# A change to a kernel

A Trainium2 kernel in Tile. Each change is traced through the code before it is run; then its result is given, and at the end why.

## The inputs

From the reference program:

~~~python
D_MODEL = 1024
BATCH = 1
SEQ = 128
DEPTH = 2
DEC_BATCH = 1
DEC_SEQ = 512
PAST_LEN = 256
GRID_W = 64
HEAD_DIM = 64
A_HEADS = 8
A_KV_HEADS = 2
A_REP = A_HEADS // A_KV_HEADS
A_WIDTH = A_HEADS * HEAD_DIM
A_KV_WIDTH = A_KV_HEADS * HEAD_DIM
Q_BLOCK = 128
ROPE_THETA = 10000.0
B_HEADS = 4
B_DK = 32
B_DV = 64
B_QK_WIDTH = B_HEADS * B_DK
B_WIDTH = B_HEADS * B_DV
GATE_RANK = 16
GATE_TAU = 16.0
C_HEADS = 4
C_DK = 64
C_DV = 64
C_QK_WIDTH = C_HEADS * C_DK
C_WIDTH = C_HEADS * C_DV
CONV_WIDTH = 5
CONV_CH = 2 * C_QK_WIDTH + C_WIDTH
CHUNK = 64
N_DIR = 2
MIX_WIDTH = A_WIDTH + B_WIDTH + C_WIDTH
D_FF = -(-(8 * D_MODEL) // (3 * 256)) * 256
PROJ_SIZES = (A_WIDTH, A_KV_WIDTH, A_KV_WIDTH,
              B_QK_WIDTH, B_QK_WIDTH, B_WIDTH, B_WIDTH, N_DIR * GATE_RANK,
              C_QK_WIDTH, C_QK_WIDTH, C_WIDTH, C_WIDTH, N_DIR * C_HEADS, N_DIR * C_HEADS)
PROJ_WIDTH = sum(PROJ_SIZES)
EPS = 1e-6
kernel_name = 'hybrid_dit_gqa_gla_deltanet_step'
def setup_inputs(seed: int = 0) -> dict:
    key = jax.random.key(seed)
    ks = jax.random.split(key, 26)
    f32 = jnp.float32
    def nrm(k, shape, s):
        return jax.random.normal(k, shape, f32) * s
    dt = jnp.exp(jax.random.uniform(ks[18], (DEPTH, N_DIR, C_HEADS), f32,
                                    math.log(1e-3), math.log(1e-1)))
    return {
        'x_prompt': nrm(ks[0], (BATCH, SEQ, D_MODEL), 1.0),
        'x_sample': nrm(ks[1], (DEC_BATCH, DEC_SEQ, D_MODEL), 1.0),
        'cache_k': nrm(ks[3], (DEC_BATCH, DEPTH, PAST_LEN, A_KV_HEADS, HEAD_DIM), 1.0),
        'cache_v': nrm(ks[4], (DEC_BATCH, DEPTH, PAST_LEN, A_KV_HEADS, HEAD_DIM), 1.0),
        'state_gla': nrm(ks[5], (DEC_BATCH, DEPTH, N_DIR, B_HEADS, B_DK, B_DV), 0.3),
        'state_delta': nrm(ks[6], (DEC_BATCH, DEPTH, N_DIR, C_HEADS, C_DK, C_DV), 0.3),
        'c': nrm(ks[2], (DEC_BATCH, D_MODEL), 1.0),
        'c_ctx': nrm(ks[7], (D_MODEL,), 1.0),
        'w_mod': nrm(ks[8], (DEPTH, D_MODEL, 6 * D_MODEL), D_MODEL ** -0.5),
        'b_mod': nrm(ks[9], (DEPTH, 6 * D_MODEL), 0.02),
        'norm_gains': 1.0 + nrm(ks[10], (DEPTH, 4, D_MODEL), 0.05),
        'w_in': nrm(ks[11], (DEPTH, D_MODEL, PROJ_WIDTH), D_MODEL ** -0.5),
        'qk_gain': 1.0 + nrm(ks[12], (DEPTH, 2, HEAD_DIM), 0.05),
        'w_gla_gate': nrm(ks[13], (DEPTH, N_DIR, GATE_RANK, B_QK_WIDTH), GATE_RANK ** -0.5),
        'b_gla_gate': nrm(ks[14], (DEPTH, N_DIR, B_QK_WIDTH), 0.1),
        'gla_norm': 1.0 + nrm(ks[15], (DEPTH, B_DV), 0.05),
        'conv_w': nrm(ks[16], (DEPTH, CONV_WIDTH, CONV_CH), CONV_WIDTH ** -0.5),
        'a_log': jnp.log(jax.random.uniform(ks[17], (DEPTH, N_DIR, C_HEADS), f32, 1.0, 16.0)),
        'dt_bias': dt + jnp.log(-jnp.expm1(-dt)),
        'delta_norm': 1.0 + nrm(ks[19], (DEPTH, C_DV), 0.05),
        'w_out': nrm(ks[20], (DEPTH, MIX_WIDTH, D_MODEL), MIX_WIDTH ** -0.5),
        'w_gate': nrm(ks[21], (DEPTH, D_MODEL, D_FF), D_MODEL ** -0.5),
        'w_up': nrm(ks[22], (DEPTH, D_MODEL, D_FF), D_MODEL ** -0.5),
        'w_down': nrm(ks[23], (DEPTH, D_FF, D_MODEL), D_FF ** -0.5),
    }
def setup_inputs(seed=0):
    import zlib
    import numpy as np
    out = dict(_drawn_inputs(seed))
    spreads = {}
    factors = {'state_gla': 8.0}
    for name, (base, spread) in spreads.items():
        noise = np.random.default_rng([zlib.crc32(name.encode()), seed]).standard_normal(out[name].shape)
        drawn = base * np.exp(spread * noise) if base else spread * noise
        out[name] = __import__('jax').numpy.asarray(drawn.astype(out[name].dtype))
    for name, factor in factors.items():
        out[name] = (out[name] * factor).astype(out[name].dtype)
    return out
~~~

## The kernel

This version passes the check below. Parts that the changes do not touch are left out, as marked.

~~~python
from contextlib import ExitStack
import numpy as np
import concourse.bass as bass
import concourse.tile as tile
from concourse import mybir
from concourse._compat import with_exitstack
F32 = mybir.dt.float32
F32R = mybir.dt.float32r
AF = mybir.ActivationFunctionType
ALU = mybir.AluOpType
AX = mybir.AxisListType
PSUM = bass.MemoryType.PSUM
D = 1024
DEPTH = 2
TCTX, TLAT = 128, 512
T = TCTX + TLAT
NT = T // 128
NCH = T // 64
KD = D // 128
HALF = T // 2
DFF = 2816
NFF = DFF // 128
PW = 2608
EPS = 1e-6
GRID_W = 64
OFF = dict(qa=0, ka=512, va=640, qb=768, kb=896, vb=1024, rb=1280, gcode=1536,
           qc=1568, kc=1824, vc=2080, gc=2336, bcac=2592)
C_ID, C_ONES, C_B64, C_TRI = 0, 128, 256, 384
C_TRIS, C_NEG, C_GM, C_ONE = 640, 768, 896, 960
C_SEL = 964
C_W = 966
# ... lines 32 to 67 left out
def _ap(base, off, dims):
    return bass.AP(base.tensor, base.offset + off, [list(base.ap[0])] + [list(x) for x in dims])
@with_exitstack
def tile_hybrid_dit(ctx: ExitStack, tc: tile.TileContext, I: dict, O: dict):
    nc = tc.nc
    PE, ACT, DVE, POOL, SP = nc.tensor, nc.scalar, nc.vector, nc.gpsimd, nc.sync
    cpool = ctx.enter_context(tc.tile_pool(name="cpool", bufs=1))
    npool = ctx.enter_context(tc.tile_pool(name="npool", bufs=2))
    gpool = ctx.enter_context(tc.tile_pool(name="gpool", bufs=1))
    def g20(i, dt, name):
        return gpool.tile([128, KD, T], dt, tag=f"g{i}", name=name)
# ... lines 79 to 81 left out
    def open_pool(key, name, side):
        st = ExitStack()
        pools[key] = (st, st.enter_context(tc.tile_pool(name=name, bufs=1, side=side, reuse_waits="tile")))
    def close_pool(key):
        pools.pop(key)[0].close()
    def P_(key):
        return pools[key][1]
    aspill = [nc.dram_tensor(f"aspill{l}", (6, 128, T), F32, kind="Internal").ap() for l in range(DEPTH)]
    gspill = [nc.dram_tensor(f"gspill{l}", (4, 128, T), F32, kind="Internal").ap() for l in range(DEPTH)]
    xspill = [nc.dram_tensor(f"xspill{l}", (128, KD, T), F32, kind="Internal").ap() for l in range(DEPTH)]
    psB = ctx.enter_context(tc.tile_pool(name="psB", bufs=2, space=PSUM))
    psS = ctx.enter_context(tc.tile_pool(name="psS", bufs=2, space=PSUM))
    def bigps(name="pb"):
        return psB.tile([128, 2, 512], F32, tag="B", name=name)
    def smallps(name="ps", ring="S"):
        return psS.tile([128, 512], F32, tag=ring, name=name)
    def cps(name):
        return smallps(name, "C")
    cst = cpool.tile([128, C_W], F32, name="cst")
# ... lines 101 to 111 left out
    def keep(i):
        if pinned:
            tc.keep_in_program_order(i)
        return i
    def mm(out, lhsT, rhs, start=True, stop=True):
        keep(PE.matmul(out, lhsT=lhsT, rhs=rhs, start=start, stop=stop))
    def pet(out, in_):
        n = in_.shape[0]
        keep(PE.transpose(out, in_, ident[:n, :n]))
    def tt(out, a, b, op, eng=None):
        (eng or DVE).tensor_tensor(out=out, in0=a, in1=b, op=op)
    def act(out, in_, f, **kw):
        i = keep(ACT.activation(out, in_, f, **kw))
        if f == AF.Silu:
            last_silu[0] = i.ins
        elif f == AF.Exp:
            last_exp[0] = i.ins
        return i
    last_silu, last_exp = [None], [None]
    def exp_ln_tables():
        with tc.issue_after(last_silu[0]):
            return ACT.preload_act_table_set("natural_log_exp_and_others").ins
    def split(hi, lo, src):
        act(hi, src, AF.Copy)
        tt(lo, src, hi.bitcast(F32), ALU.subtract)
    def bcl(ap, n):
        return ap.unsqueeze(len(ap.shape)).to_broadcast(list(ap.shape) + [n])
    def bc1(ap, n):
        return ap.unsqueeze(1).to_broadcast([ap.shape[0], n] + list(ap.shape[1:]))
    def load_cols(rows_list, n, name):
        r = P_("w0").tile([128, 128], F32, tag="rows", name=name + "_r", bufs=4)
        at = 0
        for src, k in rows_list:
            SP.dma_start(out=r[at:at + k, :], in_=src)
            at += k
        ps = smallps()
        pet(ps[:, :n], r[:n, :])
        c = cpool.tile([128, n], F32, name=name)
        DVE.tensor_copy(c, ps[:, :n])
        return c
    open_pool("x", "xp_in", "left")
    open_pool("w", "wp_mix0", "right")
    open_pool("w0", "wp_in", "right")
    WB = [2, 2]
    xT = P_("x").tile([128, KD, T], F32, tag="xT", name="xT")
    open_pool("io", "io_in", "left")
    for i in range(NT):
        xr = P_("io").tile([128, D], F32, tag="xrow", name="xr", bufs=5)
        SP.dma_start(out=xr, in_=I["x_prompt"][0] if i == 0 else I["x_sample"][0, (i - 1) * 128:i * 128, :])
        for g in range(2):
            ps = smallps()
            for k in range(4):
                pet(ps[:, k * 128:(k + 1) * 128], xr[:, (g * 4 + k) * 128:(g * 4 + k + 1) * 128])
            o = xT[:, g * 4:g * 4 + 4, i * 128:(i + 1) * 128]
            src = ps.rearrange("p (k t) -> p k t", t=128)
            if g == 0:
                DVE.tensor_copy(o, src)
            else:
                act(o, src, AF.Copy)
    close_pool("io")
    crow = P_("w0").tile([128, 128], F32, tag="rows", name="crow", bufs=4)
    SP.dma_start(out=crow[0:8, :], in_=I["c_ctx"].rearrange("(k p) -> k p", p=128))
    SP.dma_start(out=crow[8:16, :], in_=I["c"][0].rearrange("(k p) -> k p", p=128))
    csil = P_("w0").tile([128, 128], F32, tag="rows", name="csil", bufs=4)
    act(csil[:16, :], crow[:16, :], AF.Silu)
    ps = smallps()
    pet(ps[:, :16], csil[:16, :])
    cond = cpool.tile([128, KD, 32], F32, name="cond")
    DVE.memset(cond, 0.0)
    DVE.tensor_copy(cond[:, :, 0:2], ps[:, :16].rearrange("p (c k) -> p k c", c=2))
    gains = load_cols([(I["norm_gains"].rearrange("l i (k p) -> (l i k) p", p=128), 64)], 64, "gains")
    bmod = load_cols([(I["b_mod"].rearrange("l (j p) -> (l j) p", p=128), 96)], 96, "bmod")
    modc = [cpool.tile([128, 48, 2], F32, name=f"modc{l}") for l in range(DEPTH)]
    MQ = SP
    regions = []
    def mod_steps(l, nb, ring="S", early=False):
        ps = smallps("pmod", ring)
        wp = P_("w0" if early else "w")
        kn, bufs = (4, 14) if early else (2, 2)
        for kh in range(KD // kn):
            if regions:
                raw = regions[0].rearrange("p (k n) -> p k n", k=kn)
                regions.append(regions.pop(0))
            else:
                raw = wp.tile([128, kn, 256], F32, tag="mraw", name="mraw", bufs=bufs)
            (SP if early else MQ).dma_start(out=raw, in_=I["w_mod"][l, kh * kn * 128:(kh + 1) * kn * 128, nb * 256:(nb + 1) * 256]
                         .rearrange("(k p) n -> p k n", p=128))
            for i in range(kn):
                k = kh * kn + i
                j = k % 4
                mm(ps[32 * j:32 * j + 32, :256], cond[:, k, :], raw[:, i, :], start=(k < 4), stop=(k >= 4))
            if not early:
                yield
        rows = wp.tile([128, 256], F32, tag="mrows", name="mrows", bufs=2 if early else 1)
        act(rows, ps[:, :256], AF.Copy)
        yield
        ps2 = (bigps("pmodt")[:, 0, :4] if early else ps[:, 256:260]).rearrange("p (j r) -> p j r", r=2)
        for j in range(2):
            mm(ps2[:, j, :], rows[:, j * 128:(j + 1) * 128], sel)
        tt(modc[l][:, nb * 2:nb * 2 + 2, :], ps2, bcl(bmod[:, l * 48 + nb * 2:l * 48 + nb * 2 + 2], 2), ALU.add)
    def mod_gemv(chunks, hold, z):
        accs = [z[:, 1024 * i:1024 * i + 1024].rearrange("p (s n) -> p s n", s=2) for i in range(2)]
        raws = [z[:, 2048 + 512 * i:2560 + 512 * i] for i in range(6)]
        for l, c in chunks:
            acc = accs[0]
            accs.append(accs.pop(0))
            for k in range(KD):
                raw = raws[0]
                raws.append(raws.pop(0))
                SP.dma_start(out=raw, in_=I["w_mod"][l, k * 128:(k + 1) * 128, c * 512:(c + 1) * 512])
                for s in range(2):
                    if k == 0:
                        DVE.tensor_scalar(out=acc[:, s, :], in0=raw, scalar1=cond[:, k, s:s + 1], scalar2=None,
                                          op0=ALU.mult)
                    else:
                        DVE.scalar_tensor_tensor(out=acc[:, s, :], in0=raw, scalar=cond[:, k, s:s + 1],
                                                 in1=acc[:, s, :], op0=ALU.mult, op1=ALU.add)
                if k % 4 < hold:
                    yield
                yield
            ps = smallps("pmod", "C")
            for j in range(4):
                for s in range(2):
                    mm(ps[:, 2 * j + s:2 * j + s + 1], acc[:, s, j * 128:(j + 1) * 128], ones[:, 0:1])
            tt(modc[l][:, c * 4:c * 4 + 4, :], ps[:, :8].rearrange("p (j s) -> p j s", s=2),
               bcl(bmod[:, l * 48 + c * 4:l * 48 + c * 4 + 4], 2), ALU.add)
            yield
    def pair2(ap, p, b):
        return ap[:, 2 * p:2 * p + 2, halves[b]]
    class SumSq:
        def __init__(self):
            self.acc = npool.tile([128, HALF], F32, tag="acc", name="acc")
            self.n = 0
        def add(self, src):
            sq = npool.tile([128, 2, HALF], F32, tag="sq", name="sq", bufs=3)
            act(sq, src, AF.Square)
            self.n += 1
            if self.n == 1:
                tt(self.acc, sq[:, 0, :], sq[:, 1, :], ALU.add)
            elif self.n < 4:
                for i in range(2):
                    tt(self.acc, self.acc, sq[:, i, :], ALU.add)
            else:
                self.last = sq
        def rstd(self):
            ps = smallps("prs")
            for i, a in enumerate((self.acc, self.last[:, 0, :], self.last[:, 1, :])):
                mm(ps[:, :HALF], ones, a, start=(i == 0), stop=(i == 2))
            r = npool.tile([128, HALF], F32, tag="hr", name="rstd", bufs=2)
            act(r, ps[:, :HALF], AF.Ln, scale=1.0 / D, bias=epsc)
            act(r, r, AF.Exp, scale=-0.5)
            return r
    def gain_cols(l, gi, j, plus, ks=slice(0, KD), a=None):
        if a is None:
            a = npool.tile([128, KD, 2], F32, tag=f"acol{int(plus)}", name="acol")
        ak = a[:, ks, :]
        g = bcl(gains[:, (l * 4 + gi) * 8 + ks.start:(l * 4 + gi) * 8 + ks.stop], 2)
        tt(ak, modc[l][:, j * 8 + ks.start:j * 8 + ks.stop, :], g, ALU.mult)
        if plus:
            tt(ak, ak, g, ALU.add)
        return a
    def pre_norm_pair(l, b, x, r, a, shift_j, hh, hl, p, u):
        for i in range(2):
            k = 2 * p + i
            for t0, t1, s in segs[b]:
                c = slice(t0 - b * HALF, t1 - b * HALF)
                t = slice(t0, t1)
                sh = modc[l][:, shift_j * 8 + k, s:s + 1]
                DVE.scalar_tensor_tensor(out=u[:, i, c], in0=x[:, k, t], scalar=a[:, k, s:s + 1],
                                         in1=r[:, c], op0=ALU.mult, op1=ALU.mult)
                act(hh[:, k, t], u[:, i, c], AF.Identity, bias=sh)
                DVE.scalar_tensor_tensor(out=hl[:, k, t], in0=u[:, i, c], scalar=sh,
                                         in1=hh[:, k, t].bitcast(F32), op0=ALU.add, op1=ALU.subtract)
    def pre_norm(l, b, x, acc, a, shift_j, hh, hl, y):
        r = acc.rstd()
        for p in range(KD // 2):
            pre_norm_pair(l, b, x, r, a, shift_j, hh, hl, p, pair2(y, p, b))
    def post_norm(b, x, y, acc, a, nacc):
        r = acc.rstd()
        for p in range(KD // 2):
            u = pair2(y, p, b)
            tt(u, u, bc1(r, 2), ALU.mult)
            for i in range(2):
                k = 2 * p + i
                for t0, t1, s in segs[b]:
                    xs = x[:, k, t0:t1]
                    DVE.scalar_tensor_tensor(out=xs, in0=u[:, i, t0 - b * HALF:t1 - b * HALF], scalar=a[:, k, s:s + 1],
                                             in1=xs, op0=ALU.mult, op1=ALU.add)
            if nacc is not None:
                nacc.add(pair2(x, p, b))
    started = []
    def hot():
        return tc.high_priority() if started else ExitStack()
    def wsplit(raw, K, n, home=None):
        with hot():
            hi, lo = home or [P_("w").tile([128, 8, 128], F32R, tag=t, name=t, bufs=WB[1]) for t in ("whi", "wlo")]
            act(hi[:, :K, :n], raw[:, :K, :n], AF.Copy)
            tt(lo[:, :K, :n], raw[:, :K, :n], hi[:, :K, :n].bitcast(F32), ALU.subtract)
        return hi, lo
    def wload(src, K, name="wraw", home=None):
        with hot():
            raw = P_("w").tile([128, 8, 128], F32, tag="wraw", name=name, bufs=WB[0])
            SP.dma_start(out=raw[:, :K, :], in_=src.rearrange("(k p) n -> p k n", p=128))
        return wsplit(raw, K, 128, home)
    def spare_homes():
        z = g20(1, F32R, "wspare").rearrange("p k t -> p (k t)")
        z = [z[:, 1024 * i:1024 * i + 1024].rearrange("p (k n) -> p k n", n=128) for i in range(4)]
        return [(z[0], z[1]), (z[2], z[3])]
    later = []
    def tick():
        if later and next(later[0], later) is later:
            later.pop()
    def product(w, xh, xl, K, M=128):
        hi, lo = w
        ps = bigps("pmm")
        for W, xs in ((hi, (xh, xl)), (lo, (xh,))):
            for k in range(K):
                if k % (K // 2) == 0:
                    tick()
                for X in xs:
                    for b in range(2):
                        mm(ps[:M, b, :HALF], W[:, k, :M], X[:, k, b * HALF:(b + 1) * HALF],
                           start=(k == 0 and W is hi and X is xh),
                           stop=(k == K - 1 and W is lo))
        return ps
    def product_half(ws, xh, xl, K, b):
        ps = bigps("pmm")
        for i, (hi, lo) in enumerate(ws):
            for W, xs in ((hi, (xh, xl)), (lo, (xh,))):
                for k in range(K):
                    if k == 0:
                        tick()
                    for X in xs:
                        mm(ps[:, i, :HALF], W[:, k, :], X[:, k, halves[b]], start=(k == 0 and W is hi and X is xh),
                           stop=(k == K - 1 and W is lo))
        return ps
    def half2(ap):
        return ap.rearrange("p (b t) -> p b t", b=2)
    def head_rstd(src, inv, name, ring="S"):
        sq = npool.tile([128, T], F32, tag="sq", name="hsq", bufs=3)
        act(sq, src, AF.Square)
        for hs in halves:
            ps = smallps("phn", ring)
            mm(ps[:, :HALF], bones, sq[:, hs])
            r = npool.tile([128, HALF], F32, tag="hr", name=name, bufs=2)
            act(r, ps[:, :HALF], AF.Ln, scale=inv, bias=epsc)
            act(r, r, AF.Exp, scale=-0.5)
            yield hs, r
    xacc = [SumSq() for _ in range(2)]
    for b in range(2):
        for p in range(KD // 2):
            xacc[b].add(pair2(xT, p, b))
    hh, hl = g20(0, F32R, "hh"), g20(1, F32R, "hl")
    steps = [mod_steps(0, nb, "SC"[i % 2], True) for i, nb in enumerate((0, 4, 1, 5, 2, 6, 3, 7))]
    next(steps[0])
    pinned.append(True)
    with tc.issue_after(exp_ln_tables()):
        r0 = [xacc[b].rstd() for b in range(2)]
        a1 = None
        for at in range(8):
            if at < 7:
                next(steps[at + 1])
            next(steps[at], None)
            if at % 2:
                p = at // 2
                a1 = gain_cols(0, 0, 1, True, slice(2 * p, 2 * p + 2), a1)
                u = npool.tile([128, 2, HALF], F32, tag="sq", name="u", bufs=3)
                pre_norm_pair(0, 0, xT, r0[0], a1, 0, hh, hl, p, u)
        pinned.clear()
        for p in range(KD // 2):
            u = npool.tile([128, 2, HALF], F32, tag="sq", name="u", bufs=3)
            pre_norm_pair(0, 1, xT, r0[1], a1, 0, hh, hl, p, u)
    pre_w = [wload(I["w_in"][0, :, OFF["qc"] + 128 * t:OFF["qc"] + 128 * t + 128], KD) for t in (4, 5)]
    convw = load_cols([(I["conv_w"].rearrange("l w (t p) -> (l w t) p", p=128), 60)], 60, "convw")
    hr = P_("w0").tile([128, 128], F32, tag="rows", name="hr", bufs=4)
    for half in range(2):
        cs = slice(half * 64, half * 64 + 64)
        SP.dma_start(out=hr[0:4, cs], in_=I["qk_gain"].rearrange("l i e -> (l i) e"))
        SP.dma_start(out=hr[4:6, cs], in_=I["gla_norm"])
        SP.dma_start(out=hr[6:8, cs], in_=I["delta_norm"])
    hps = smallps()
    pet(hps[:, :8], hr[:8, :])
    hgain = cpool.tile([128, 8], F32, name="hgain")
    DVE.tensor_copy(hgain, hps[:, :8])
    qgain = cpool.tile([128, 2], F32, name="qgain")
    DVE.tensor_scalar(out=qgain, in0=hgain[:, 0:4:2], scalar1=0.125, scalar2=None, op0=ALU.mult)
    alog = cpool.tile([128, 16], F32, name="alog")
    SP.dma_start(out=alog, in_=I["a_log"].rearrange("l d h -> (l d h)").partition_broadcast(128))
    dtb = cpool.tile([128, 2, 8], F32, name="dtb")
    SP.dma_start(out=dtb.rearrange("p l x -> p (l x)"),
                 in_=I["dt_bias"].rearrange("l d h -> (l d h)").partition_broadcast(128))
    nea = cpool.tile([128, 2, 8], F32, name="nea")
    act(nea.rearrange("p l x -> p (l x)"), alog, AF.Exp)
    DVE.tensor_scalar(out=nea, in0=nea, scalar1=-1.0, scalar2=None, op0=ALU.mult)
    wgg = []
    for l in range(DEPTH):
        w = cpool.tile([64, 256], F32, name=f"wgg{l}")
        POOL.memset(w, 0.0)
        for d in range(2):
            SP.dma_start(out=w[16 * d:16 * d + 16, 128 * d:128 * d + 128], in_=I["w_gla_gate"][l, d])
        SP.dma_start(out=w[48:49, :], in_=I["b_gla_gate"][l].rearrange("d k -> (d k)").unsqueeze(0))
        wgg.append(w)
    for l in range(DEPTH):
        SP.dma_start(out=xspill[l], in_=xT)
        if l:
            close_pool("f")
        close_pool("x")
        if l:
            close_pool("m")
        if l:
            close_pool("w")
            open_pool("w", f"wp_mix{l}", "right")
        else:
            close_pool("w0")
        WB[:] = [2, 2]
        open_pool("mix", f"mix{l}", "left")
        mp = P_("mix")
        def p5(tag, name):
            return mp.tile([128, 1280], F32, tag=tag, name=name)
        def t2(name, dt=F32):
            return mp.tile([128, T], dt, tag="t2", name=name, bufs=4)
        def small(shape, tag, bufs=2):
            return mp.tile(shape, F32, tag=tag, name=tag, bufs=bufs)
        for _ in range(3):
            t2("place")
        for tag, n in (("vtb", 1280), ("qb", T), ("kb", T), ("gsm", T), ("kq", 2560), ("vtc", 1280), ("ktc", 1280),
                       ("att0", 1280), ("att1", 1280), ("TPT0", 1280), ("TPT1", 1280)):
            mp.tile([128, n], F32, tag=tag, name="place")
        open_pool("inv", f"inv{l}", "left")
        def t5(name):
            return P_("inv").tile([128, 1280], F32, tag="t5", name=name, bufs=6)
        if l == 0:
            for d in ("TPT0","TPT1"):
                z = p5(d, "mraws")
                regions += [z[:, 0:512], z[:, 512:1024]]
            later.append(m for nb in range(8, 20) for m in mod_steps(0, nb))
        def proj(col):
            return product(wload(I["w_in"][l, :, col:col + 128], KD), hh, hl, KD)
        def to_token(dst, src, j, ring="S"):
            for i0, n in ((0, 4), (4, 1)):
                pt = smallps("ptok", ring)
                for i in range(n):
                    pet(pt[:, i * 128:(i + 1) * 128], src[:, (i0 + i) * 128:(i0 + i + 1) * 128])
                act(dst[:, i0:i0 + n, j * 128:(j + 1) * 128],
                    pt[:, :n * 128].rearrange("p (i e) -> p i e", e=128), AF.Copy)
        def to_units(dst, src, j):
            for i0, n in ((0, 4), (4, 1)):
                pt = cps("ptok")
                for i in range(n):
                    pet(pt[:, i * 128:(i + 1) * 128], src[:, (i0 + i) * 128:(i0 + i + 1) * 128])
                pv = pt[:, :n * 128].rearrange("p (i e) -> p i e", e=128)
                for p in range(2):
                    for x in range(2):
                        o = dst[64 * x:64 * x + 64, 2 * i0 + p:2 * (i0 + n):2, j, :]
                        v = pv[64 * p:64 * p + 64, :, 64 * x:64 * x + 64]
                        if p == x:
                            act(o, v, AF.Copy)
                        else:
                            DVE.tensor_copy(o, v)
        kq = mp.tile([128, 2560], F32, tag="kq", name="kq").rearrange("p (j c t) -> p j c t", j=2, c=2)
        vtc = p5("vtc", "vtc").rearrange("p (c j e) -> p c j e", c=NCH, j=2)
        def conv(t, cb):
            y = t5("cy")
            for w in range(5):
                wc = convw[:, l * 30 + w * 6 + t:l * 30 + w * 6 + t + 1]
                if w == 0:
                    DVE.tensor_scalar(out=y[:, :642], in0=cb[:, 0:642], scalar1=wc, scalar2=None, op0=ALU.mult)
                else:
                    DVE.scalar_tensor_tensor(out=y[:, :642], in0=cb[:, w:w + 642], scalar=wc, in1=y[:, :642],
                                             op0=ALU.mult, op1=ALU.add)
            dst = kq[:, t % 2, 1 if t < 2 else 0, :] if t < 4 else t2("vfc")
            act(dst[:, 0:128], y[:, 0:128], AF.Silu)
            act(dst[:, 128:640], y[:, 130:642], AF.Silu)
            if t >= 4:
                to_units(vtc, dst, t - 4)
        for ts in ((4, 5), (2, 3), (0, 1)):
            ws, cbs = [], []
            for t in ts:
                ws.append(pre_w.pop(0) if pre_w else wload(I["w_in"][l, :, OFF["qc"] + 128 * t:OFF["qc"] + 128 * t + 128], KD))
                cb = t5("cb")
                POOL.memset(cb[:, 0:2], 0.0)
                POOL.memset(cb[:, 130:132], 0.0)
                POOL.memset(cb[:, 644:648], 0.0)
                cbs.append(cb)
            started.append(True)
            for b in range(2):
                ps = product_half(ws, hh, hl, KD, b)
                for i, cb in enumerate(cbs):
                    if b == 0:
                        act(cb[:, 2:130], ps[:, i, 0:128], AF.Copy)
                        act(cb[:, 132:324], ps[:, i, 128:320], AF.Copy)
                    else:
                        act(cb[:, 324:644], ps[:, i, 0:320], AF.Copy)
            for t, cb in zip(ts, cbs):
                conv(t, cb)
# ... lines 507 to 511 left out
        with tc.high_priority():
            raw = P_("w").tile([128, 8, 128], F32, tag="wraw", name="wsm", bufs=WB[0])
# ... lines 514 to 519 left out
        gsm = mp.tile([128, T], F32, tag="gsm", name="gsm")
# ... lines 521 to 554 left out
        E = [P_("inv").tile([128, 1280], F32, tag=f"E{d}", name="E").rearrange("p (u t) -> p u t", u=20)
# ... lines 556 to 571 left out
        for c, t in ((0, 0), (0, 1), (1, 0), (1, 1)):
            v = kq[:, t, c, :]
            for hs, r in head_rstd(v, 1.0, "lrstd", "C"):
# ... lines 575 to 577 left out
                else:
                    tt(v[:, hs], v[:, hs], r, ALU.mult)
        ktc = p5("ktc", "ktc").rearrange("p (c j e) -> p c j e", c=NCH, j=2)
        for j in range(2):
            to_units(ktc, kq[:, j, 0, :], j)
        attc = [p5(f"att{d}", "attc").rearrange("p (u t) -> p u t", u=20) for d in range(2)]
        for c0 in range(0, NCH, 2):
            ps = cps("pkk")
# ... lines 586 to 595 left out
        A = E
# ... lines 597 to 603 left out
        for d in range(2):
# ... lines 605 to 616 left out
            DVE.tensor_copy(_ap(x, 0, [[33, 32]]), bT[:, d, :])
            Mx.append(m)
            X.append(x)
        for jj in range(31):
            n, m = 31 - jj, jj + 1
            tvs = []
            for d in range(2):
                j = jj if d == 0 else 31 - jj
                r0, c0 = (j + 1, 0) if d == 0 else (0, j)
                tv = P_("inv").tile([128, 256], F32, tag=f"fs{d}", name="fs")[:, :n * m].rearrange("p (a b) -> p a b", a=n)
                tt(tv, _ap(Mx[d], r0 * 32 + j, [[32, n], [0, m]]), _ap(X[d], j * 32 + c0, [[0, n], [1, m]]), ALU.mult)
                tvs.append((_ap(X[d], r0 * 32 + c0, [[32, n], [1, m]]), tv))
            for xblk, tv in tvs:
                tt(xblk, xblk, tv, ALU.subtract)
        TPT = []
        for d in range(2):
            f, g = d, 1 - d
            TD = t5("TD")[:, :1024].rearrange("p (u t) -> p u t", u=32)
# ... lines 635 to 640 left out
            Y = t5("Y")[:, :T].rearrange("p (u s) -> p u s", u=20)
            tp = p5(f"TPT{d}", "TPT").rearrange("p (u t) -> p u t", u=20)
            POOL.memset(tp, 0.0)
            for u0, n in ((0, 16), (16, 4)):
                py = cps("py")
# ... lines 646 to 654 left out
            for u0, n in ((0, 16), (16, 4)):
# ... lines 656 to 659 left out
                for rf in rfs:
                    act(tp[rf, u0:u0 + n, 32 * g:32 * g + 32], py[rf, :n * 32].rearrange("p (u s) -> p u s", s=32),
                        AF.Copy, scale=-1.0)
            TPT.append(tp)
        close_pool("inv")
        def rope(x):
            xl = x[:, TCTX:T]
            rot = npool.tile([128, T], F32, tag="sq", name="rot", bufs=3)[:, :512]
            DVE.stream_shuffle(out=rot, in_=xl, mask=[(i + 16) % 32 for i in range(32)])
            tt(rot, rot, sin, ALU.mult)
            tt(xl, xl, cos, ALU.mult)
            tt(xl, xl, rot, ALU.add)
        def norm_rope(x, col, name):
            for hs, r in head_rstd(x, 1.0 / 64.0, name):
                DVE.scalar_tensor_tensor(out=x[:, hs], in0=x[:, hs], scalar=col, in1=r, op0=ALU.mult, op1=ALU.mult)
            rope(x)
        ropet = mp.tile([128, 1024], F32, tag="rope", name="rope")
# ... lines 677 to 683 left out
        qb = mp.tile([128, T], F32, tag="qb", name="qb")
        ps = proj(OFF["qb"])
        act(half2(qb), ps[:, :, :HALF], AF.Copy, scale=32.0 ** -0.5)
        kb = mp.tile([128, T], F32, tag="kb", name="kb")
        ps = proj(OFF["kb"])
        act(half2(kb), ps[:, :, :HALF], AF.Copy)
        vtb = p5("vtb", "vtb").rearrange("p (i e) -> p i e", i=NT)
        for j in range(2):
            vb = t2("vb")
# ... lines 693 to 695 left out
        for j in (5, 1, 2, 3):
# ... lines 697 to 699 left out
            SP.dma_start(out=aspill[l][j], in_=z)
        while later:
            tick()
        regions.clear()
        close_pool("w")
        m32 = g20(0, F32, "m32")
# ... lines 706 to 709 left out
        def btile(n, tag):
            return bp.tile([128, n], F32, tag=tag, name=tag)
        gl, SB, dg = btile(1280, "gl"), btile(1280, "SB"), btile(T, "dgB")
        qId = [btile(T, f"qI{d}") for d in range(2)]
        def gate_half(g0, b):
            g = npool.tile([128, 2, HALF], F32, tag="sq", name="gate", bufs=3)
            for j in range(2):
                SP.dma_start(out=g[:, j, :], in_=gspill[l][g0 + j][:, halves[b]])
            return g
        def gated_out(k0, gain, gate, b, ring):
            o = m32[:, k0:k0 + 2, halves[b]]
            sq = npool.tile([128, 2, HALF], F32, tag="sq", name="osq", bufs=3)
            act(sq, o, AF.Square)
            for j in range(2):
                ps = smallps("phn", ring)
                mm(ps[:, :HALF], bones, sq[:, j, :])
                r = npool.tile([128, HALF], F32, tag="hr", name="orstd", bufs=2)
# ... lines 727 to 731 left out
        def group_a():
# ... lines 733 to 735 left out
            vA = ap.tile([128, T], F32, tag="PT", name="vA", bufs=2)
            SP.dma_start(out=vA, in_=aspill[l][5])
            V = ap.tile([128, 7, 128], F32, tag="V", name="V")
# ... lines 739 to 742 left out
            ko = ap.tile([128, 128], F32, tag="nr", name="ko", bufs=2)
# ... lines 744 to 751 left out
            KH, KL = [], []
            def keys(g):
                a = kv[:, g * 896:(1 + g) * 896].bitcast(F32R)
                b = kv[:, (2 + g) * 896:(3 + g) * 896].bitcast(F32R)
                own, oth = slice(64 * g, 64 * g + 64), slice(64 * (1 - g), 64 * (1 - g) + 64)
                for src, cs in ((kA, slice(0, T)), (kct, slice(T, 896))):
                    act(a[own, cs], src[own, :], AF.Copy)
                    act(a[oth, cs], src[own, :], AF.Copy)
                    for o in (own, oth):
                        tt(b[o, cs], src[own, :], a[own, cs].bitcast(F32), ALU.subtract)
                KH.append(a)
                KL.append(b)
            keys(0)
            yield
            for j in range(4):
# ... lines 767 to 773 left out
                qs = ap.tile([128, 2, T], F32R, tag="qs", name="qs", bufs=2)
# ... lines 775 to 781 left out
                for qt in range(NT):
                    nk, wb, nb = (1, 128, 1) if qt == 0 else (6, 384, 2)
                    kt0 = 0 if qt == 0 else 128
                    rs = ap.tile([128, 2], F32, tag="rs", name="rs", bufs=2)
                    PT, pS = [], []
                    for x in range(2):
                        ps = bigps("pS")
                        pS.append(ps)
                        for b in range(nb):
                            ksl = slice(kt0 + b * wb, kt0 + (b + 1) * wb)
                            ql = qs[:, x, qt * 128:(qt + 1) * 128]
                            mm(ps[:, b, :wb], ql, KH[g][:, ksl], start=True, stop=False)
                            mm(ps[:, b, :wb], ql, KL[g][:, ksl], start=False, stop=True)
                        nm = ap.tile([128, 1], F32, tag="nm", name="nm", bufs=2)
                        DVE.tensor_reduce(out=nm, in_=ps[:, :nb, :wb], axis=AX.XY, op=ALU.max, negate=True)
                        Pm = ap.tile([128, 768], F32, tag="Pm", name="Pm", bufs=2)
                        act(Pm[:, :nk * 128].rearrange("p (b t) -> p b t", b=nb), ps[:, :nb, :wb], AF.Exp,
                            bias=nm, accum_out=rs[:, x:x + 1])
                        pT = ap.tile([128, 6, 128], F32, tag="PT", name="PT", bufs=2)
                        for b in range(nb):
                            n = min(3, nk)
                            for k in range(n):
                                pet(ps[:, b, k * 128:(k + 1) * 128], Pm[:, (3 * b + k) * 128:(3 * b + k + 1) * 128])
                            o = pT[:, 3 * b:3 * b + n, :].rearrange("p k t -> p (k t)")
                            act(o, ps[:, b, :n * 128], AF.Copy)
                        PT.append(pT)
                    po, pn = pS[0][:, 0, 384:512], pS[1][:, 0, 384:512]
                    for k in range(nk):
# ... lines 810 to 812 left out
                    ri = ap.tile([128, 2], F32, tag="ri", name="ri", bufs=2)
# ... lines 814 to 816 left out
                    nr = ap.tile([128, 128], F32, tag="nr", name="nr", bufs=2)
# ... lines 818 to 820 left out
        def decays():
            for d in range(2):
                e = bp.tile([128, 1280], F32, tag=f"eg{d}", name="eg").rearrange("p (j t) -> p j t", j=2)
                for j in range(2):
                    for i0, n in ((0, 4), (4, 1)):
# ... lines 826 to 831 left out
                        act(e[:, j, i0 * 128:(i0 + n) * 128], ps[:, :n * 128], AF.Exp)
                eg.append(e)
        def group_c():
            oC = m32[:, 6:8, :]
            S = {}
            seqs = {}
            for d in range(2):
                for s in range(2):
# ... lines 840 to 846 left out
                    S[d, s] = st
                    c = [0, 1] if s == 0 else list(range(2, 10))
                    seqs[d, s] = c if d == 0 else c[::-1]
            seen = set()
# ... lines 851 to 903 left out
        def group_b():
            def b2(name):
                return bp.tile([128, T], F32, tag="b2", name=name, bufs=6)
# ... lines 907 to 921 left out
            SB = SB.rearrange("p (d c v) -> p d c v", d=2, c=NCH)
            qb3, kb3 = (z.rearrange("p (c t) -> p c t", t=64) for z in (qb, kb))
            bcum = []
            for d in range(2):
                b = b2("bcum")
                for i0, n in ((0, 4), (4, 1)):
# ... lines 928 to 930 left out
                    act(b[:, i0 * 128:(i0 + n) * 128], ps[:, :n * 128], AF.Copy, scale=1.0 / 16.0)
                bcum.append(b)
            yield
            att = bp.tile([128, 1280], F32, tag="gl", name="attB").rearrange("p (i h t) -> p i h t", i=NT, h=4)
            for d in range(2):
# ... lines 936 to 948 left out
                tt(q, q, qb, ALU.mult)
                qI.append(q)
                orders = ([0, 1], list(range(2, 10))) if d == 0 else ([1, 0], list(range(9, 1, -1)))
                POOL.memset(SB[:, d, orders[0][0], :], 0.0)
                SP.dma_start(out=SB[:, d, orders[1][0], :], in_=I["state_gla"][0, l, d].rearrange("h k v -> (h k) v"))
                pu = [smallps("pu") for _ in range(2)]
                for seq in orders:
                    for c in (seq if seq is orders[0] else seq[:-1]):
                        P = slice(64 * (c % 2), 64 * (c % 2) + 64)
# ... lines 958 to 1017 left out
            for i0, n in ((0, 4), (4, 1)):
# ... lines 1019 to 1030 left out
                for p in range(2):
                    pi = smallps("poi")
                    P = slice(64 * p, 64 * p + 64)
# ... lines 1034 to 1049 left out
        A, B, C = group_a(), group_b(), group_c()
# ... lines 1051 to 1063 left out
        close_pool("mix")
        close_pool("a")
        open_pool("x", f"xp{l}", "left")
        xT = P_("x").tile([128, KD, T], F32, tag="xT", name="xT")
        open_pool("f", f"ffn{l}", "left")
        open_pool("w", f"wp_ffn{l}", "right")
        open_pool("m", f"yp{l}", "right")
        fp = P_("f")
        def fsplit(name):
            return [fp.tile([128, KD, T], F32R, tag=t, name=name + t) for t in ("fh", "fl")]
        WB[:] = [2, 6]
        mhh, mhl = fsplit("m")
        for b, t in enumerate(halves):
            with tc.high_priority() if b else ExitStack():
                if b:
                    gated_out(4, 4, gate, 1, "S")
                    order.close()
                for k in (6, 7, 0, 1, 2, 3, 4, 5):
                    split(mhh[:, k, t], mhl[:, k, t], m32[:, k, t])
        def run_units(units, ahead, load, step, between=None):
            first, last = ahead
            n = len(units)
            seq = []
            for g in ([units[:first]] if first else []) + [[u] for u in units[first:n - last]] + \
                    ([units[n - last:]] if last else []):
                late = g[-1:] + g[:-1] if last and g[-1] == units[-1] else g
                seq += [(u, 0) for u in g] + [(u, 1) for u in late]
            W = {}
            for at, (u, b) in enumerate(seq):
                if between is not None and at == len(seq) - last:
                    between()
                if u not in W:
                    W[u] = load(u)
                step(u, b, W[u])
        y = P_("m").tile([128, KD, T], F32, tag="y", name="y")
        acc = [SumSq() for _ in range(2)]
        def w_out_load(p):
            if p == 2:
                SP.dma_start(out=xT, in_=xspill[l])
            return [wload(I["w_out"][l, :, n * 128:(n + 1) * 128], KD, home=spare[n % 2] if p == 3 else None)
                    for n in (2 * p, 2 * p + 1)]
        def w_out_step(p, b, ws):
            ps = product_half(ws, mhh, mhl, KD, b)
            with hot():
                act(pair2(y, p, b), ps[:, :, :HALF], AF.Copy)
                acc[b].add(pair2(y, p, b))
        spare = spare_homes()
        hh, hl = g20(0, F32R, "hh"), g20(1, F32R, "hl")
        a0, a1 = gain_cols(l, 1, 2, False), gain_cols(l, 2, 4, True)
        def turn(b):
            xacc = SumSq()
            post_norm(b, xT, y, acc[b], a0, xacc)
            pre_norm(l, b, xT, xacc, a1, 3, hh, hl, y)
        run_units(list(range(4)), (0, 4), w_out_load, w_out_step, lambda: turn(0))
        turn(1)
        last_norm = last_exp[0]
        if l + 1 < DEPTH:
            SP.dma_start(out=xspill[l + 1], in_=xT)
            z = P_("x").tile([128, KD, T], F32, tag="xT", name="mgemv").rearrange("p k t -> p (k t)")
            later.append(mod_gemv([(l, 10), (l, 11)] + [(l + 1, c) for c in range(12)], 2, z))
        y = P_("m").tile([128, KD, T], F32, tag="y", name="yf")
        for f0, f1 in ((0, 6), (6, 14), (14, 22)):
            fh, fl = fsplit("f")
            if f1 == NFF:
                acc = [SumSq() for _ in range(2)]
            def up_load(j):
                return [wload(I[w][l, :, j * 128:(j + 1) * 128], KD) for w in ("w_gate", "w_up")]
            def up_step(j, b, ws):
                ps = product_half(ws, hh, hl, KD, b)
                sg_ = fp.tile([128, HALF], F32, tag="sg", name="sg", bufs=2)
                with tc.issue_after(last_norm):
                    act(sg_, ps[:, 0, :HALF], AF.Silu)
                tt(sg_, ps[:, 1, :HALF], sg_, ALU.mult)
                split(fh[:, j - f0, halves[b]], fl[:, j - f0, halves[b]], sg_)
            def down_load(p):
                return [wload(I["w_down"][l, f0 * 128:f1 * 128, n * 128:(n + 1) * 128], f1 - f0,
                              home=spare[n % 2] if f1 == NFF and p == 3 else None) for n in (2 * p, 2 * p + 1)]
            def down_step(p, b, ws):
                ps = product_half(ws, fh, fl, f1 - f0, b)
                if f0 == 0:
                    act(pair2(y, p, b), ps[:, :, :HALF], AF.Copy)
                elif f1 < NFF:
                    tt(pair2(y, p, b), ps[:, :, :HALF], pair2(y, p, b), ALU.add)
                else:
                    with hot():
                        tt(pair2(y, p, b), ps[:, :, :HALF], pair2(y, p, b), ALU.add)
                        acc[b].add(pair2(y, p, b))
            run_units(list(range(f0, f1)), (3 if f0 == 0 else 0, 0), up_load, up_step)
            if f1 < NFF:
                run_units(list(range(4)), (0, 0), down_load, down_step)
        if l + 1 < DEPTH:
            while later:
                tick()
            xT = P_("x").tile([128, KD, T], F32, tag="xT", name="xT")
            SP.dma_start(out=xT, in_=xspill[l + 1])
            a1 = gain_cols(l + 1, 0, 1, True)
        a0 = gain_cols(l, 3, 5, False)
        spare = spare_homes()
        if l + 1 < DEPTH:
            hh, hl = g20(0, F32R, "hh"), g20(1, F32R, "hl")
        tables = ExitStack()
        def turn(b):
            if b == 0:
                tables.enter_context(tc.issue_after(exp_ln_tables()))
            xacc = SumSq() if l + 1 < DEPTH else None
            post_norm(b, xT, y, acc[b], a0, xacc)
            if l + 1 < DEPTH:
                pre_norm(l + 1, b, xT, xacc, a1, 0, hh, hl, y)
        run_units(list(range(4)), (0, 4), down_load, down_step, lambda: turn(0))
        turn(1)
        tables.close()
    close_pool("f")
    close_pool("m")
    close_pool("w")
    open_pool("io", "io_out", "left")
    for i in range(NT):
        xr = P_("io").tile([128, D], F32, tag="xrow", name="yr", bufs=3)
        for g in range(2):
            ps = smallps()
# ... lines 1183 to 1191 left out
_INS = ["x_prompt", "x_sample", "cache_k", "cache_v", "state_gla", "state_delta", "c", "c_ctx", "w_mod", "b_mod",
        "norm_gains", "w_in", "qk_gain", "w_gla_gate", "b_gla_gate", "gla_norm", "conv_w", "a_log", "dt_bias",
        "delta_norm", "w_out", "w_gate", "w_up", "w_down"]
_OUTS = [("y_prompt", (1, TCTX, D)), ("y_sample", (1, TLAT, D)),
         ("new_cache_k", (1, DEPTH, TCTX, 2, 64)), ("new_cache_v", (1, DEPTH, TCTX, 2, 64)),
         ("new_state_gla", (1, DEPTH, 2, 4, 32, 64)), ("new_state_delta", (1, DEPTH, 2, 4, 64, 64))]
def kernel(**inputs):
# ... lines 1199 to 1204 left out
    for name, a in named.items():
        arrays[f"in_{name}_dram"] = a
        I[name] = nc.dram_tensor(f"in_{name}_dram", a.shape, mybir.dt.from_np(a.dtype), kind="ExternalInput").ap()
    for name, shape in _OUTS:
        O[name] = nc.dram_tensor(f"out_{name}_dram", shape, F32, kind="ExternalOutput").ap()
# ... lines 1210 to 1214 left out
~~~

## The check

Each version is built for the chip and then run in the instruction-level simulator with its race detector on. The run must end, and the outputs must be finite and agree with the reference within bounds. A version can fail by a data race, a semaphore race, a deadlock, NaN or inf, wrong values, a read of memory that it has not written, or a refusal by the build. The simulator fills memory that was never written with NaN and refuses most reads of bytes that still belong to an earlier tile. Tile gives a tile its slot at its first write; tiles of one tag take their slots in the order in which the code first writes them, while other ready work may be reordered; a deadlock over slots is found when the kernel is built.

## Change 1, to the kernel above

~~~diff
--- before.py
+++ after.py
@@ -209,9 +209,8 @@
         for j in range(2):
             mm(ps2[:, j, :], rows[:, j * 128:(j + 1) * 128], sel)
         tt(modc[l][:, nb * 2:nb * 2 + 2, :], ps2, bcl(bmod[:, l * 48 + nb * 2:l * 48 + nb * 2 + 2], 2), ALU.add)
-    def mod_gemv(chunks, hold, z):
-        accs = [z[:, 1024 * i:1024 * i + 1024].rearrange("p (s n) -> p s n", s=2) for i in range(2)]
-        raws = [z[:, 2048 + 512 * i:2560 + 512 * i] for i in range(6)]
+    def mod_gemv(chunks, hold, accs, raws):
+        accs = [a.rearrange("p (s n) -> p s n", s=2) for a in accs]
         for l, c in chunks:
             acc = accs[0]
             accs.append(accs.pop(0))
@@ -320,7 +319,7 @@
     later = []
     def tick():
         if later and next(later[0], later) is later:
-            later.pop()
+            later.pop(0)
     def product(w, xh, xl, K, M=128):
         hi, lo = w
         ps = bigps("pmm")
@@ -441,10 +440,12 @@
         def t5(name):
             return P_("inv").tile([128, 1280], F32, tag="t5", name=name, bufs=6)
         if l == 0:
-            for d in ("TPT0","TPT1"):
+            for d in ("att0", "att1"):
                 z = p5(d, "mraws")
                 regions += [z[:, 0:512], z[:, 512:1024]]
-            later.append(m for nb in range(8, 20) for m in mod_steps(0, nb))
+            later.append(mod_gemv([(0, c) for c in (4, 5, 6, 7)], 1,
+                                  [p5(d, "maccs")[:, 0:1024] for d in ("TPT0", "TPT1")], list(regions)))
+            later.append(m for nb in range(16, 20) for m in mod_steps(0, nb))
         def proj(col):
             return product(wload(I["w_in"][l, :, col:col + 128], KD), hh, hl, KD)
         def to_token(dst, src, j, ring="S"):
@@ -1120,7 +1121,9 @@
         if l + 1 < DEPTH:
             SP.dma_start(out=xspill[l + 1], in_=xT)
             z = P_("x").tile([128, KD, T], F32, tag="xT", name="mgemv").rearrange("p k t -> p (k t)")
-            later.append(mod_gemv([(l, 10), (l, 11)] + [(l + 1, c) for c in range(12)], 2, z))
+            later.append(mod_gemv([(l, 10), (l, 11)] + [(l + 1, c) for c in range(12)], 2,
+                                  [z[:, 1024 * i:1024 * i + 1024] for i in range(2)],
+                                  [z[:, 2048 + 512 * i:2560 + 512 * i] for i in range(6)]))
         y = P_("m").tile([128, KD, T], F32, tag="y", name="yf")
         for f0, f1 in ((0, 6), (6, 14), (14, 22)):
             fh, fl = fsplit("f")
~~~

### Trace

1. The hunks, in order.
- `mod_gemv` takes `accs` and `raws` instead of slicing `z`.
- `tick()` pops with `later.pop(0)`; `later` can now hold two generators.
- At `l == 0` the four 512-wide `regions` move from tags TPT0/TPT1 to att0/att1. Two new tiles `maccs` take TPT0/TPT1. Chunks 4..7 go through `mod_gemv` (PSUM ring "C", hold 1), and nb 16..19 stay with `mod_steps` (ring "S", through `regions`).
- The layer-end call slices `z` itself before passing it.

2. Signature and layer-end call. The old slices were `z[:, 1024*i:...]` for two accumulators and `z[:, 2048 + 512*i:...]` for six raws. The new call passes exactly these, and the `rearrange("p (s n) -> p s n", s=2)` is kept inside. Each 1024 columns become [128, 2, 512]. z has 8 × 640 = 5120 columns and the last raw ends at 2048 + 3072 = 5120, so the layer-end behaviour is unchanged.

3. Columns of `modc`. The former nb 8..15 wrote columns 2·nb, that is 16..31. Chunks 4..7 write `c * 4:c * 4 + 4`: 16..19, 20..23, 24..27 and 28..31. nb 16..19 write 32..39, the early steps wrote 0..15, and layer-end chunks 10 and 11 write 40..47. Each column is written once; 16..23 are written before `gain_cols(l, 1, 2, False)` reads them, and 32..39 before `gain_cols(l, 2, 4, True)` does. `while later: tick()` completes them in the mix phase.

4. Arithmetic of the gemv. For k = 0 `tensor_scalar` writes `acc[:, s, :]`, so no unwritten byte is read in `maccs`. For k = 1..7 the accumulate reads raw and acc in SBUF, with a pointer scalar `cond[:, k, s:s + 1]`; all start at partition 0, which is legal for VectorE. Then the matmul of `acc[:, s, j*128:...]` with `ones[:, 0:1]` sums over partitions into column 2j+s, and `(j s)` unpacks it. The eight matmuls hit disjoint columns with `start=True`. The Trainium skill's PSUM page says a first matmul clears bits, not data, and none of these groups accumulates further, so the earlier columns survive.

5. Buffers. raws are `z[:, 0:512]` and `z[:, 512:1024]` of att0 and att1, four regions inside 1280 columns. The DMA source is 128 × 512. With k = 0..7 each region is used twice per chunk; k = 4 overwrites the region that k = 0 read, and that write-after-read falls inside one tracked tile. `list(regions)` is a copy, so rotation in the gemv does not disturb the list `mod_steps` rotates. Both hold views of the same two tiles, and dependencies go by tile bytes.

6. Ticks. `product` with K = 8 ticks at k = 0 and 4 for each of two W: 4. `product_half` ticks 2 × 2 = 4. The conv loop calls it 6 times: 24. Lines 507 to 511, 514 to 519 and 521 to 554 are left out. The spill buffer `gspill` has four entries and one small projection is prepared, so about 5 products and 20 ticks are plausible there, 44 in all; the printed lines do not fix this.

7. Gemv length. With hold 1 the extra yield comes at k = 0 and 4: 8 + 2 + 1 = 11 yields per chunk, 44 for four. The last raw read (k = 7 of chunk 7) runs at tick 43 and the last `acc` read and ring "C" tile at tick 44. Tick 45 only exhausts the generator. If the count in step 6 holds, every gemv access is traced before `attc` and before `pkk`, so ring "C" has no gemv tile behind a stalled `pkk`.

8. `pop(0)`. At tick 45 `next(later[0], later)` returns `later` and the finished generator leaves from the front. `pop()` would have removed the wrong one. With one generator the two forms agree.

9. Suspicion: `mod_steps` for nb 16..19 still uses `regions`, now in att0/att1, and it starts at tick 46, after `attc` has been traced on those same slots. Is that a slot cycle? Each nb has 4 raw yields plus one, so the last region read is at yield 19, tick 64. After the inverse come, in the printed lines, qb 4, kb 4, and vb, two projections by the loop, 8: 16 ticks from 45 on, more if the left-out lines 677 to 683 project too. The j = 5 projection gives another 4. So the first write of `attc` must wait for the release of `mraws`, whose last readers come later in code.

10. What do those readers need? The DMA on SP writes slots that `mraws` already holds. The matmuls need a "pmod" tile on ring "S"; the copy needs `mrows`. None takes data from `attc`. The path from `attc` runs through `pkk`, `py` and `to_units`, printed as `cps`, ring "C". The projections use `bigps`, `hh`, `hl` and the "w" pool, again independent of `attc`. Ready work may pass stalled work, so `mod_steps` goes ahead, `mraws` is released, and `attc` gets its slot.

11. Is there a holder that closes the loop? `rope` writes `rot` in tag "sq" and multiplies by `sin`, which lies in `ropet`. That tag is first made after `close_pool("inv")`, but in the `mix` pool, which is still open, so it does not reuse inv bytes. A blocked `rot` could hold "sq" and then stop `hsq`, "phn" and ring "S". The loop order is `(5, 1, 2, 3)`: j = 5 is the value projection (`vA` loads `aspill[l][5]`) and needs no rope. Tick 64 precedes j = 1, so region reads finish before this loop's j = 1 to 3. The margin is small, and it rests on step 6.

12. Compare the passing version. It needed 12 × 5 = 60 yields with about 44 ticks before `tp`, so its readers of TPT `mraws` also straddled the first write of `tp`, ending at about tick 59. The stretch from `attc` to `tp` is newly straddled. Its printed PSUM uses are `cps` only; lines 586 to 616 are partly left out, and an "S" or "B" tile there would matter. It cannot be settled from the printed lines.

13. `tp` on TPT0/TPT1 after `maccs`: the last `acc` reads are the matmuls at tick 33 (TPT0) and tick 44 (TPT1), so each `POOL.memset(tp, 0.0)` waits only for those on its own tag. At l = 1 the block is skipped and `regions` has been cleared. SBUF does not grow, since all four tags were already reserved at 1280 columns.

14. Weighing. Columns, shapes, initial writes and generator order close. The riskiest access is the `mod_steps` read of att0/att1 after `attc` is traced; it is closed by ring "S" for `pmod` against `cps` on the inverse path. A slot deadlock is the remaining possibility if an unseen line uses ring "S" there or gives fewer ticks. The forecast is a pass.

Verdict before the run: it passes the check (chance of passing: 69 in 100).

### Result

The version passed the check. It also gave the right result on a Trainium2 chip.

## Why change 1 passed

A near version read memory that it had not written, or went out of bounds:

~~~text
RuntimeError: Attempt to read data for sbuf tensor modc0_178 (id: 20) accessed memory that's uninitialized
~~~

From that version to this one:

~~~diff
--- before.py
+++ after.py
@@ -320,5 +320,5 @@
     def tick():
         if later and next(later[0], later) is later:
-            later.pop()
+            later.pop(0)
     def product(w, xh, xl, K, M=128):
         hi, lo = w
~~~

The place where it most easily breaks is the hand-over between two generators in `later`: the gemv for chunks 4..7 is first and `mod_steps` for nb 16..19 second. `tick()` always advances `later[0]`, and when that is exhausted the line `later.pop(0)` drops that same entry.

The near version differs only there. With `later.pop()`, exhaustion of the gemv drops the last entry, the unstarted `mod_steps` generator. The finished gemv stays in front, so the following tick exhausts it again and empties the list. `while later: tick()` then finds nothing to do. nb 16..19 never run, so columns 32..39 of `modc[0]` are never written. The message names `modc0_178` as uninitialized. The reader is likely `gain_cols(l, 2, 4, True)` at l = 0, which reads columns 32..39; the message does not name the instruction. The deciding rule comes from the code: the generator removed must be the one advanced.

With the right one removed, the columns are covered: early steps 0..15, gemv 16..31, `mod_steps` 32..39, later chunks 10 and 11 give 40..47. Before this change the list held one generator at a time, so `pop()` and `pop(0)` removed the same entry.

The trace in hindsight. Step 8 decided it, together with the column map in step 3: `pop()` would remove the waiting generator, and columns 32..39 have no other writer. Step 8 did not carry this through to the unwritten columns, and step 14 ranked the att0/att1 slot wait as riskiest instead; the near version's failure was elsewhere. One detail of step 10 is wrong: both printed `to_units` calls come before `attc`, so the path from `attc` does not run through them; its argument does not need that. The recounts hold: 11 yields per chunk, 44 in all, exhaustion at tick 45, last region read at tick 64; step 6's estimate only decides where in the code these ticks fall.

Steps 6, 7 and 9 to 13 rested on left-out lines or on step 6's guess of about 20 ticks. The pass settles the doubt in steps 9 to 12: the build found no slot deadlock. It does not confirm the tick count.

To carry over. When a change puts a second generator into a work list that only ever held one, check that the entry removed on exhaustion is the entry that was advanced, and list which tile columns the dropped one alone would write.
